# A change to a kernel

A Trainium2 kernel in raw Bass. Each change is traced through the code before it is run; then its result is given, and at the end why.

## The inputs

From the reference program:

~~~python
D_MODEL = 1024
BATCH = 1
SEQ = 256
DEPTH = 2
HEAD_DIM = 64
QBLOCK = 128
A_HEADS = 8
A_KV = 2
A_WINDOW = 128
B_HEADS = 8
B_KV = 2
CMP_BLOCK = 32
CMP_STRIDE = 16
CMP_HIDDEN = 128
SEL_BLOCK = 64
SEL_TOPN = 16
B_WINDOW = 512
SEL_QCHUNK = 16
C_HEADS = 8
BRANCH_WIDTH = 512
N_BRANCH = 3
REL_BUCKETS = 32
REL_MAX_DIST = 128
D_FF = 2816
FFN_RES = 0.5
N_SUB = 3
EPS = 1e-6
IN_WIDTH = (A_HEADS + 2 * A_KV) * HEAD_DIM + (B_HEADS + 6 * B_KV) * HEAD_DIM + 3 * B_HEADS + 3 * C_HEADS * HEAD_DIM + N_BRANCH * D_MODEL
kernel_name = "hybrid_gated_swa_nsa_stickbreak_macaron"
_drawn_inputs = setup_inputs
def setup_inputs(seed: int = 0) -> dict:
    key = jax.random.key(seed)
    ks = jax.random.split(key, 20)
    f32 = jnp.float32
    def nrm(k, shape, scale):
        return jax.random.normal(k, shape, f32) * scale
    D = D_MODEL
    return {
        "x": nrm(ks[0], (BATCH, SEQ, D), 1.0),
        "c": nrm(ks[1], (BATCH, D), 1.0),
        "rel_bias": nrm(ks[2], (REL_BUCKETS, A_HEADS + B_HEADS), 0.5),
        "ada_w": nrm(ks[3], (DEPTH, D, N_SUB * 3 * D), 0.5 * D ** -0.5),
        "ada_b": nrm(ks[4], (DEPTH, N_SUB * 3 * D), 0.02),
        "ln_pre": 1.0 + nrm(ks[5], (DEPTH, N_SUB, D), 0.02),
        "ln_post": 1.0 + nrm(ks[6], (DEPTH, N_SUB, D), 0.02),
        "ffn_w_gate": nrm(ks[7], (DEPTH, 2, D, D_FF), D ** -0.5),
        "ffn_w_up": nrm(ks[8], (DEPTH, 2, D, D_FF), D ** -0.5),
        "ffn_w_down": nrm(ks[9], (DEPTH, 2, D_FF, D), D_FF ** -0.5),
        "w_in": nrm(ks[10], (DEPTH, D, IN_WIDTH), D ** -0.5),
        "attn_sinks": nrm(ks[11], (DEPTH, A_HEADS), 1.0),
        "cmp_pos": nrm(ks[12], (DEPTH, 2, CMP_BLOCK, HEAD_DIM), 0.1),
        "cmp_w1": nrm(ks[13], (DEPTH, 2, CMP_BLOCK * HEAD_DIM, CMP_HIDDEN), (CMP_BLOCK * HEAD_DIM) ** -0.5),
        "cmp_w2": nrm(ks[14], (DEPTH, 2, CMP_HIDDEN, HEAD_DIM), CMP_HIDDEN ** -0.5),
        "w_branch": nrm(ks[15], (DEPTH, N_BRANCH, BRANCH_WIDTH, D), BRANCH_WIDTH ** -0.5),
        "w_out": nrm(ks[16], (DEPTH, D, D), D ** -0.5),
    }
def setup_inputs(seed=0):
    import zlib
    import numpy as np
    out = dict(_drawn_inputs(seed))
    spreads = {}
    factors = {'ln_pre': 4.462, 'ln_post': 5.434, 'attn_sinks': 5.002, 'cmp_pos': 4.661}
    for name, (base, spread) in spreads.items():
        noise = np.random.default_rng([zlib.crc32(name.encode()), seed]).standard_normal(out[name].shape)
        drawn = base * np.exp(spread * noise) if base else spread * noise
        out[name] = __import__('jax').numpy.asarray(drawn.astype(out[name].dtype))
    for name, factor in factors.items():
        out[name] = (out[name] * factor).astype(out[name].dtype)
    return out
~~~

## The kernel

This version passes the check below. Parts that the changes do not touch are left out, as marked.

~~~python
from contextlib import ExitStack
import concourse.bass as bass
from concourse import mybir
F32 = mybir.dt.float32
F32R = mybir.dt.float32r
ACT = mybir.ActivationFunctionType
ALU = mybir.AluOpType
AX = mybir.AxisListType
P = 128
D = 1024
S = 256
DEPTH = 2
DH = 64
HEADS = 8
HPG = 4
FF = 2816
NSUB = 3
CMP_BLOCK = 32
CMP_STRIDE = 16
NCMP = (S - CMP_BLOCK) // CMP_STRIDE + 1
IN_WIDTH = 6680
EPS = 1e-6
NEG = -1e30
KC = D // P
TOK = S // P
RING = 3
UNIT = 2048
LOADS = 2
FB = 256
FSTEPS = FF // FB
FFN_UNITS = 3 * FSTEPS
SUMS_AHEAD = 8
ADA_STEPS = 8
ADA_COLS = (4 * D, 3 * D)
MIX_ADA_LOAD = {15: 0, 20: 1, 21: 2, 24: 3, 25: 4, 27: 5, 28: 6, 29: 7}
MIX_ADA_SUM = {17: 0, 19: 1, 20: 2, 22: 3, 23: 4, 24: 5, 25: 6, 26: 7}
QKV_UNITS = 14
MIX_UNITS = QKV_UNITS + 3 * 6 + 4
LAYER_UNITS = 2 * FFN_UNITS + MIX_UNITS
GATE_COL = 2048
MERGE_COL = 3608
MOD = 3 * D
JOBS = ([("a", h) for h in range(HEADS)]
        + [(k, h) for h in range(HEADS) for k in ("slc", "win")]
        + [("c", h) for h in range(HEADS)])
NJ = len(JOBS)
def job_slots(step):
    if 3 <= step <= 6:
        first = 2 * (step - 3)
    elif 9 <= step <= 16:
        first = HEADS + 2 * (step - 9)
    elif 19 <= step <= 24:
        first = 3 * HEADS + 2 * (step - 19)
    else:
        return range(0)
    return range(first, first + 2)
def pair_done(n):
    kind, h = JOBS[n]
    if h % 2 == 0 or kind == "slc":
        return None
    return {"a": 0, "win": 4, "c": 8}[kind] + h // 2
def trunk_program(nc, A, out):
    ctx = ExitStack()
    with ctx:
        def sb(name, shape, dt=F32):
            return ctx.enter_context(nc.sbuf_tensor(name, shape, dt))
        def sem(name):
            return ctx.enter_context(nc.semaphore(name))
# ... lines 69 to 81 left out
        neg_tri = sb("neg_tri", [P, P])
        neg_ones = sb("neg_ones", [P, P])
        causal01 = sb("causal01", [P, 3 * P])
        causal_neg = sb("causal_neg", [P, 3 * P])
        cmp_neg = sb("cmp_neg", [P, TOK, NCMP])
        cmp_01 = sb("cmp_01", [P, TOK, NCMP])
# ... lines 88 to 91 left out
        sink = sb("sink", [P, DEPTH, HEADS])
# ... lines 93 to 111 left out
        AR = 15872
        arena = sb("arena", [P, AR])
        def region(at, *shape, parts=P):
            n = 1
            for d_ in shape:
                n *= d_
            v = arena[0:parts, at:at + n]
            if len(shape) == 2:
                return v.rearrange("p (a b) -> p a b", b=shape[1])
            if len(shape) == 3:
                return v.rearrange("p (a b c) -> p a b c", b=shape[1], c=shape[2])
            return v
# ... lines 124 to 131 left out
        SCR = AR - 2048
# ... lines 133 to 161 left out
        ps = ctx.enter_context(nc.psum_tensor("ps", [P, 8, 512], F32))
        GU, TB, MODB = 4, 6, 7
        QB, MB, SB, MID, OB = 0, 2, 4, 6, 7
        const_in = sem("const_in")
        ident_in = sem("ident_in")
        c_in = sem("c_in")
        flip_in = sem("flip_in")
        setup_in = [sem(f"setup_in{i}") for i in range(4)]
        x_in = sem("x_in")
        raw_full = [sem(f"raw_full{i}") for i in range(RING)]
# ... lines 172 to 254 left out
        def branch_in(i, c, ts=slice(0, S)):
            return act_hi[:, i % 2, c, ts], act_lo[:, i % 2, c, ts]
        def mods_before(l, s):
            return l * 4 * NSUB + (3, 9, 12, 15)[s]
        def h_part(half, t):
            return slice(0, P), slice(4 * half, 4 * half + 4), slice(t * P, t * P + P)
        def branch_out(it, t):
            return ps[:, (SB if it == 5 else QB) + t, :]
        OWN = 512
        class Own:
            def __init__(self, eng, s):
                self.eng, self.s, self.n, self.base = eng, s, 0, 0
            def end(self):
                assert self.n < OWN
                self.eng.sem_inc(self.s, OWN - self.n)
            def counted(self, ins):
                ins.then_inc(self.s, 1)
                self.n += 1
            def done(self, ins):
                self.counted(ins)
                self.eng.wait_ge(self.s, self.base + self.n)
        block = ctx.enter_context(nc.Block())
        def used(l, k):
            return l * LAYER_UNITS + k + RING + 1
        def unit_of(l, k):
            return l * LAYER_UNITS + k
        def ada_width(f):
            return ADA_COLS[f] // ADA_STEPS
        def ada_view(f, half):
            w = ada_width(f)
            at = 2 * MOD + half * 4 * w
            return arena[:, at:at + 4 * w].rearrange("p (c n) -> p c n", n=w)
        def ada_before(l, f, j):
            return (l * 2 + f) * KC * ADA_STEPS + (j - 1) * KC
        def unit_parts(k, l, j):
# ... lines 290 to 292 left out
            if 0 <= q < FFN_UNITS:
                kind, j = j
                if kind == "D":
                    rows = A["ffn_w_down"][l, f, bass.ds(j * FB, FB), :].rearrange("(c p) n -> p c n", p=P)
                    v = r.rearrange("p (c n) -> p c n", n=D)
                    return [(v[:, c], rows[:, c]) for c in range(2)]
                v = r.rearrange("p (c n) -> p c n", n=2 * FB)
                k0 = 0 if kind == "GA" else 4 * P
                return [(v[:, :, i * FB:(i + 1) * FB],
                         A[w][l, f, k0:k0 + 4 * P, bass.ds(j * FB, FB)].rearrange("(c p) n -> p c n", p=P))
                        for i, w in enumerate(("ffn_w_gate", "ffn_w_up"))]
            v_ = k - FFN_UNITS
            if v_ < QKV_UNITS:
                col = 256 * v_ if v_ < 8 else GATE_COL + 24 + 256 * (v_ - 8)
                v = r.rearrange("p (c n) -> p c n", n=256)
                src = A["w_in"][l, :, col:col + 256].rearrange("(c p) n -> p c n", p=P)
                return [(v[:, 4 * i:4 * i + 4], src[:, 4 * i:4 * i + 4]) for i in range(2)]
            v_ -= QKV_UNITS
            if v_ < 18:
                i, half, part = v_ // 6, v_ // 3 % 2, v_ % 3
                v = r.rearrange("p (c n) -> p c n", n=512)
                if part < 2:
                    c0 = MERGE_COL + i * D + half * 512
                    src = A["w_in"][l, part * 512:part * 512 + 512, c0:c0 + 512]
                else:
                    src = A["w_branch"][l, i, :, half * 512:half * 512 + 512]
                src = src.rearrange("(c p) n -> p c n", p=P)
                return [(v[:, 2 * e:2 * e + 2], src[:, 2 * e:2 * e + 2]) for e in range(2)]
            v_ -= 18
            rows = A["w_out"][l, v_ * 256:v_ * 256 + 256, :].rearrange("(c p) n -> p c n", p=P)
# ... lines 323 to 325 left out
        def _(sp):
            sp.dma_start(ident[:, :], A["k_ident"]).then_inc(ident_in, 16)
            sp.dma_start(arena[0:KC, 12288:12288 + P], A["c"].rearrange("b (c p) -> (b c) p", p=P)).then_inc(c_in, 16)
            sp.dma_start(buckets[0:33].rearrange("r a b -> r (a b)"), A["k_buckets"]).then_inc(setup_in[1], 16)
            sp.dma_start(rel[0:32], A["rel_bias"]).then_inc(setup_in[1], 16)
            def first_modulation(n):
                if n >= 4:
                    sp.wait_ge(ada_done, n - 3)
                b, k = n // KC, n % KC
                sp.dma_start(ada_raw[:, n % 4, :],
                             A["ada_w"][0, k * P:k * P + P, b * D:b * D + D]).then_inc(ada_full[n % 4], 16)
# ... lines 337 to 339 left out
            sp.dma_start(arena[0:48, 12416:12416 + P],
                         A["ln_pre"].rearrange("l s (c p) -> (l s c) p", p=P)).then_inc(setup_in[0], 16)
            sp.dma_start(arena[0:48, 12544:12544 + P],
                         A["ln_post"].rearrange("l s (c p) -> (l s c) p", p=P)).then_inc(setup_in[0], 16)
            sp.dma_start(arena[0:72, 12672:12672 + 2 * P].rearrange("r (l p) -> r l p", p=P),
                         A["ada_b"].rearrange("l (r p) -> r l p", p=P)).then_inc(setup_in[0], 16)
            sp.dma_start(arena[0:DH, 12928:12928 + 2 * DH].rearrange("r (l d) -> r l d", d=DH),
                         A["cmp_pos"].rearrange("l k j d -> (k j) l d")).then_inc(setup_in[0], 16)
            for n in range(4, 16):
                first_modulation(n)
            def load(l, k, j=None):
                sp.wait_ge(lo_ready, unit_of(l, k) + 1)
                for dst, src in unit_parts(k, l, j):
                    sp.dma_start(dst, src).then_inc(raw_full[k % RING], 16)
            def ffn(l, f):
                k0 = f * (FFN_UNITS + MIX_UNITS)
                load(l, k0, ("GA", 0))
                load(l, k0 + 1, ("GB", 0))
                def step(j, ada_1=None, ada_0=None):
                    for i, kind in enumerate(("GA", "GB", "D")):
                        sp.wait_ge(lo_ready, unit_of(l, k0 + i) + j * 3)
                        for dst, src in unit_parts(k0 + 2 + i, l, (kind, j - 1 if kind == "D" else j)):
                            sp.dma_start(dst, src).then_inc(raw_full[(k0 + 2 + i) % RING], 16)
                        if i == ada_1:
                            ada_load(j - 2, 1)
                        if i == ada_0:
                            ada_load(j - 1, 0)
                def ada_load(j, half):
                    if f == 0:
                        ada_half_load(j, half)
                    else:
                        with sp.If(l < DEPTH - 1):
                            ada_half_load(j, half)
                def ada_half_load(j, half):
                    w = ada_width(f)
                    lw, col = (l, MOD) if f == 0 else ((l + 1) % DEPTH, 0)
                    sp.wait_ge(ada_sums, ada_before(l, f, j) + 4 * half - 4 + SUMS_AHEAD)
                    sp.dma_start(ada_view(f, half),
                                 A["ada_w"][lw, 4 * P * half:4 * P * half + 4 * P, bass.ds(col + (j - 1) * w, w)]
                                 .rearrange("(c p) n -> p c n", p=P)).then_inc(ada_half[half], 16)
                step(1)
                sp.wait_ge(ada_done, 24)
                step(2, ada_0=2)
                with sp.Fori(3, ADA_STEPS + 2) as j:
                    step(j, ada_1=0, ada_0=2)
                step(ADA_STEPS + 2, ada_1=0)
                load(l, k0 + FFN_UNITS - 1, ("D", FSTEPS - 1))
            with sp.Fori(0, DEPTH) as l:
                ffn(l, 0)
                for v in range(MIX_UNITS):
                    if v == 3:
                        sp.wait_ge(rows_ps, l * 4 + 3)
                        for e in range(2):
                            rows = A["cmp_w1"][l, e].rearrange("(c p) h -> p c h", p=P)
                            for half in range(2):
                                cs = slice(8 * half, 8 * half + 8)
                                sp.dma_start(w1[:, e, cs], rows[:, cs]).then_inc(w1_in, 16)
                        for e in range(2):
                            sp.dma_start(w2k[:, e, :], A["cmp_w2"][l, 0]).then_inc(w1_in, 16)
                        sp.dma_start(w2v[:, :], A["cmp_w2"][l, 1]).then_inc(w1_in, 16)
                        sp.dma_start(g_raw[:, :, :], A["w_in"][l, :, GATE_COL:GATE_COL + 24].rearrange("(c p) n -> p c n", p=P)).then_inc(bg_in, 16)
                    load(l, FFN_UNITS + v)
                    if v in MIX_ADA_LOAD:
                        k = MIX_ADA_LOAD[v]
                        if k >= 2:
                            sp.wait_ge(mix_sums, l * KC + k - 1)
                        else:
                            sp.wait_ge(sc_done, l * NJ + (8, 24)[k])
                        sp.dma_start(mix_raw[k % 2], A["ada_w"][l, k * P:k * P + P, 2 * MOD + D:3 * MOD]).then_inc(mix_ada[k % 2], 16)
                ffn(l, 1)
            sp.wait_ge(x_done, DEPTH * NSUB * TOK + TOK)
            sp.dma_start(out[0].rearrange("(t p) d -> p t d", p=P), x[:, :, :]).then_inc(out_sem, 16)
            sp.wait_ge(out_sem, 16)
        @block.gpsimd
        def _(pool):
            pool.memset(sel[:, 0:31], 0.0)
            pool.memset(sel[:, 32:63], 0.0)
            pool.memset(sel[:, 31:32], 1.0).then_inc(setup_in[3], 1)
            pool.memset(neg_ones[:, :], -1.0).then_inc(setup_in[3], 1)
            pool.memset(eps_t[:, :], EPS).then_inc(setup_in[3], 1)
            pool.memset(hid_v[:, :, :, :], 0.0).then_inc(setup_in[3], 1)
            pool.memset(cmp_p[:, :, :], 0.0).then_inc(setup_in[3], 1)
            for n in range(16, 24):
                pool.wait_ge(ada_done, n - 3)
                k = n % KC
                pool.dma_start(ada_raw[:, n % 4, :], A["ada_w"][0, k * P:k * P + P, 2 * D:3 * D]).then_inc(ada_gate[n % 4], 16)
        @block.scalar
        def _(act):
            own = Own(act, act_own)
            def hi_parts(l, k):
                u = unit_of(l, k)
                act.wait_ge(raw_full[k % RING], l * (16 * LOADS * LAYER_UNITS // RING) + 16 * LOADS * (k // RING + 1) )
                act.wait_ge(unit_used, u + 1)
                act.activation(w_hi[:, k % RING, :], w_raw[:, k % RING, :], ACT.Copy).then_inc(hi_ready, 1)
            def rms_of_x(l, s, t):
                act.wait_ge(x_done, l * 6 + 2 * s + t + 1)
                own.done(act.activation(xs[:, t, :], x[:, t, :], ACT.Square, accum_out=stat[:, t:t + 1]))
                act.activation(stat[:, 2 + t:3 + t], stat[:, t:t + 1], ACT.Sqrt, scale=1.0 / D,
                               bias=eps_t[:, 0:1]).then_inc(xrms_done, 1)
            def rms_of_y(l, s, t):
                if t == 0:
                    act.wait_ge(y_half, l * NSUB + s + 1)
                else:
                    act.wait_ge(unit_used, used(l, (FFN_UNITS, FFN_UNITS + MIX_UNITS, LAYER_UNITS)[s] - 1))
                own.done(act.activation(junk.rearrange("p (a b) -> p a b", b=512), ps[:, 2 * t:2 * t + 2, :],
                                        ACT.Square, accum_out=stat[:, 4 + t:5 + t]))
                act.activation(stat[:, 6 + t:7 + t], stat[:, 4 + t:5 + t], ACT.Sqrt, scale=1.0 / D,
                               bias=eps_t[:, 0:1]).then_inc(yrms_done, 1)
            def split_h(l, s):
                for half in range(2):
                    act.wait_ge(h_ps, (l * NSUB + s) * 4 + 2 * half + 2)
                    for c in range(4):
                        kc = 4 * half + c
                        ins = act.activation(hbuf[:, kc, P:S], ps[:, 2 + half, c * P:c * P + P], ACT.Identity,
                                             scale=mod_a[:, s % 3, kc:kc + 1], bias=modc[:, s % 3, kc:kc + 1])
                    own.counted(ins)
                    part = h_part(half, 0)
                    act.wait_ge(h32_ready, (l * NSUB + s) * 2 + half + 1)
                    act.activation(h_hi[part], hbuf[part], ACT.Copy).then_inc(hhi_ready, 1)
                    part = h_part(half, 1)
                    act.wait_ge(act_own, own.base + own.n)
                    act.activation(h_hi[part], hbuf[part], ACT.Copy).then_inc(hhi_ready, 1)
            def sqrt_table():
                own.done(act.activation(jst[:, 0, 11:12], eps_t[:, 0:1], ACT.Sqrt))
            def boundary(l, s):
                sqrt_table()
                for t in range(TOK):
                    rms_of_y(l, s, t)
                for t in range(TOK):
                    rms_of_x(l, s + 1, t)
                act.wait_ge(mod_made, mods_before(l, s + 1))
                split_h(l, s + 1)
            def ffn(l, f):
# ... lines 473 to 489 left out
                    def units(i):
                        k = k0 + 3 + i
                        act.wait_ge(raw_full[k % RING], l * (16 * LOADS * LAYER_UNITS // RING) + j * (16 * LOADS) + 16 * LOADS * (k // RING + 1))
                        act.wait_ge(unit_used, unit_of(l, k) + j * 3 + 1)
                        act.activation(w_hi[:, k % RING, :], w_raw[:, k % RING, :], ACT.Copy).then_inc(hi_ready, 1)
                    step(j, 3 * j, units)
                def next_units(i):
                    if i == 2:
                        return
                    if f == 0:
                        hi_parts(l, k0 + FFN_UNITS + i)
                    else:
                        with act.If(l < DEPTH - 1):
                            hi_parts(l, LAYER_UNITS + i)
                step(FSTEPS - 1, 3 * FSTEPS - 3, next_units)
            def front(l, n):
# ... lines 506 to 519 left out
                if kind == "a":
                    act.activation(st[:, 6:8], st[:, 2:4], ACT.Exp, bias=sink[:, bass.ds(l, 1), h])
                act.activation(job_p[:, b, P:3 * P], job_s[:, b, P:3 * P], ACT.Exp, bias=st[:, 3:4],
                               accum_out=st[:, 5:6]).then_inc(front_done, 1)
            def back(l, n):
                b = n % 2
                if JOBS[n][0] == "c":
                    act.wait_ge(mask_done, l * HEADS + n - 24 + 1)
                    act.activation(job_t[:, b, :], job_t[:, b, :], ACT.Exp).then_inc(pt_ready, 1)
                    return
                act.wait_ge(mid_done, l * NJ + n + 1)
                if n >= 2:
                    act.wait_ge(pv_done, l * NJ + n - 1)
                act.activation(job_t[:, b, :], ps[:, MID, 0:3 * P], ACT.Copy).then_inc(pt_ready, 1)
            def pair_out(l, n):
                q = pair_done(n)
                if q is None:
                    return
                act.wait_ge(pv_done, l * NJ + n + 1)
                act.activation(branch_in(q // 4, q % 4)[0], ps[:, OB, 0:S], ACT.Copy).then_inc(y_hi, 1)
            def jobs(l, step):
                for n in job_slots(step):
                    if 4 <= n:
                        pair_out(l, n - 4)
                for n in job_slots(step):
                    if 2 <= n < NJ + 2:
                        back(l, n - 2)
                    if n < NJ:
                        front(l, n)
                    if n % 2 == 0 and n >= 3 * HEADS:
                        hi_parts(l, FFN_UNITS + step + 3)
                for n in job_slots(step):
                    if n < NJ and JOBS[n][0] == "c":
                        if n % 2 == 0:
                            act.wait_ge(act_own, own.base + own.n)
                        b = n % 2
                        act.activation(job_s[:, b, :], job_s[:, b, :], ACT.Ln, bias=1.0).then_inc(front_done, 1)
            act.wait_ge(setup_in[3], 5)
            act.wait_ge(setup_dve, 1)
            act.activation(c_act[:, :], stat[:, 8:16], ACT.Silu).then_inc(setup_in[3], 1)
            act.wait_ge(setup_dve, 3)
            act.dma_start(A["scratch"][:, :, :].rearrange("a h n -> h a n"), vec[0:8, :, 0:384]).then_inc(scratch_out, 16)
            act.dma_start(flip, A["k_flip"]).then_inc(flip_in, 16)
            act.wait_ge(scratch_out, 16)
            sc = A["scratch"]
            for i in range(2):
                act.dma_start(bias[:, HEADS * i:HEADS * i + HEADS, :],
                              bass.AP(tensor=sc.tensor, offset=i * 8 * 384, ap=[[1, P], [384, 8], [1, 256]])).then_inc(setup_in[2], 16)
            for dst, src in ((neg_tri, "k_negtri"), (causal01, "k_causal01"), (causal_neg, "k_causalneg")):
                act.dma_start(dst[:, :], A[src]).then_inc(const_in, 16)
            act.dma_start(cmp_neg[:, :, :], A["k_cmpneg"]).then_inc(const_in, 16)
            act.dma_start(cmp_01[:, :, :], A["k_cmp01"]).then_inc(const_in, 16)
            act.dma_start(sink[:, :, :].rearrange("p l h -> p (l h)"),
                          A["attn_sinks"].rearrange("l h -> (l h)").unsqueeze(0).to_broadcast([P, DEPTH * HEADS])).then_inc(const_in, 16)
            act.wait_ge(x_in, 16)
            sqrt_table()
            for t in range(TOK):
                rms_of_x(0, 0, t)
            for i in range(4):
                act.wait_ge(setup_pe, 9 + i)
                act.activation(bias[:, 4 * i:4 * i + 4, :].rearrange("p a b -> p (a b)").rearrange("p (a b) -> p a b", b=512),
                               ps[:, 4 + 2 * (i % 2):6 + 2 * (i % 2), :], ACT.Copy).then_inc(setup_act, 1)
            hi_parts(0, 0)
            hi_parts(0, 1)
            act.wait_ge(mod_made, mods_before(0, 0))
            split_h(0, 0)
            hi_parts(0, 2)
            own.end()
            with act.Fori(0, DEPTH) as l:
                own.n, own.base = 0, l * OWN + OWN
                ffn(l, 0)
                boundary(l, 0)
                hi_parts(l, FFN_UNITS + 2)
                act.wait_ge(const_in, 6 * 16)
                for v in range(MIX_UNITS):
                    if v < QKV_UNITS:
                        if v not in (2, 5, 6, 7):
                            act.wait_ge(unit_used, used(l, FFN_UNITS + v))
                            bank = ps[:, QB + v % 2, :]
                            if v in (0, 1, 3, 4, 8, 9):
                                dst = {0: aq, 1: aq, 3: bq, 4: bq, 8: cq, 9: cq}[v]
                                b0 = {0: 0, 1: 2, 3: 0, 4: 2, 8: 0, 9: 2}[v]
                                act.activation(dst[:, b0:b0 + 2, :], bank.rearrange("p (a b) -> p a b", b=S),
                                               ACT.Copy, scale=DH ** -0.5).then_inc(q_out_act, 1)
                            elif v in (10, 11):
                                act.activation(ck[:, 2 * (v - 10):2 * (v - 10) + 2, :],
                                               bank.rearrange("p (a b) -> p a b", b=S), ACT.Copy).then_inc(q_out_act, 1)
                            else:
                                act.activation(cv[:, :, 256 * (v - 12):256 * (v - 12) + 256].rearrange("p t (a b) -> p t a b", b=P),
                                               bank.rearrange("p (a t b) -> p t a b", a=2, b=P), ACT.Copy).then_inc(q_out_act, 1)
                    if v == 5:
                        act.wait_ge(bg_in, l * 16 + 16)
                        act.activation(g_hi[:, :, :], g_raw[:, :, :], ACT.Copy).then_inc(bg_hi, 1)
                    if v == 6:
                        act.wait_ge(hid_ps, l + 1)
                        act.activation(hid_rows, ps[0:2 * NCMP, MB, 0:2 * P].rearrange("n (k h) -> n k h", k=2),
                                       ACT.Gelu_apprx_tanh).then_inc(hid_ready, 1)
                    if v == 7:
                        act.wait_ge(bg_ps, l + 1)
# ... lines 619 to 637 left out
                    if v in (30, 32):
                        for q in range(2):
                            act.wait_ge(m_ps, l * 4 + (v - 30) + q + 1)
                            dst = act_hi[:, 1, 2 * q:2 * q + 2, :] if v == 30 else h_hi[:, 4 + 2 * q:6 + 2 * q, :]
                            act.activation(dst, ps[:, MID + q, :].rearrange("p (a b) -> p a b", b=S),
                                           ACT.Copy).then_inc(mhi_ready, 1)
                    if v < MIX_UNITS - 1 and not any(n >= 3 * HEADS for n in job_slots(v)):
                        hi_parts(l, FFN_UNITS + v + 3)
                boundary(l, 1)
                hi_parts(l, FFN_UNITS + MIX_UNITS + 2)
                ffn(l, 1)
                before = own.n
                with act.If(l < DEPTH - 1):
                    boundary(l, 2)
                    own.end()
                    hi_parts(l, LAYER_UNITS + 2)
            own.n, own.base = before, DEPTH * OWN
            sqrt_table()
            for t in range(TOK):
                rms_of_y(DEPTH - 1, 2, t)
        @block.vector
        def _(dve):
            own = Own(dve, dve_own)
            mods = Own(dve, mod_made)
            def lo_parts(l, k):
                u = unit_of(l, k)
                dve.wait_ge(hi_ready, u + 1)
                dve.tensor_tensor(w_lo[:, k % RING, :], w_raw[:, k % RING, :], w_hi[:, k % RING, :].bitcast(F32),
                                  ALU.subtract).then_inc(lo_ready, 1)
            def rows_out(n, r):
                dve.wait_ge(rows_ps, n)
                dve.tensor_copy(rows[0:r, :], ps[0:r, MODB, 0:P]).then_inc(rows_ready, 1)
            def shift(l, s, at):
                c0 = (l * NSUB + s) * 24
                mods.counted(dve.tensor_tensor(modc[:, s, 0:KC], ps[:, MODB, 256 + at:256 + at + KC], adab_t[:, bass.ds(c0, KC)], ALU.add))
            def gain(l, s, at):
                c0 = (l * NSUB + s) * 24 + KC
                g0 = (l * NSUB + s) * KC
                mods.done(dve.tensor_tensor(modc[:, s, KC:2 * KC], ps[:, MODB, 256 + at:256 + at + KC], adab_t[:, bass.ds(c0, KC)], ALU.add))
                mods.counted(dve.scalar_tensor_tensor(out=mod_a[:, s, :], in0=modc[:, s, KC:2 * KC], scalar=1.0,
                                                  in1=ln_t[:, 0, bass.ds(g0, KC)], op0=ALU.add, op1=ALU.mult))
            def gate(l, s, at):
                c0 = (l * NSUB + s) * 24 + 2 * KC
                g0 = (l * NSUB + s) * KC
                mods.done(dve.tensor_tensor(mod_g[:, s, :], ps[:, MODB, 256 + at:256 + at + KC], adab_t[:, bass.ds(c0, KC)], ALU.add))
                dve.scalar_tensor_tensor(out=mod_g[:, s, :], in0=mod_g[:, s, :],
                                         scalar=1.0 if s == 1 else 0.5,
                                         in1=ln_t[:, 1, bass.ds(g0, KC)], op0=ALU.mult, op1=ALU.mult).then_inc(mod_ready, 1)
            def gate_turned(s, n):
                dve.wait_ge(gt_ps, n)
                dve.tensor_copy(gt[:, s % 2, :], ps[0:KC, MODB, 384:512]).then_inc(gt_ready, 1)
            def scale_x(l, s, t):
                dve.wait_ge(xrms_done, (l * NSUB + s) * 2 + t + 1)
                own.done(dve.reciprocal(stat[:, t:t + 1], stat[:, 2 + t:3 + t]))
                dve.tensor_scalar(out=xs[:, t, :], in0=x[:, t, :], scalar1=stat[:, t:t + 1], scalar2=None,
                                  op0=ALU.mult).then_inc(xs_ready, 1)
# ... lines 694 to 707 left out
            def gate_copy(l, s):
                dve.wait_ge(g_ps, l * NSUB + s + 1)
                own.counted(dve.tensor_copy(gate_sb, ps[:, GU:GU + 2, :]))
            def residual(l, s, t):
                dve.wait_ge(yrms_done, (l * NSUB + s) * 2 + t + 1)
                own.done(dve.reciprocal(stat[:, 4 + t:5 + t], stat[:, 6 + t:7 + t]))
                own.done(dve.scalar_tensor_tensor(out=xs[:, t, :].rearrange("p (a b) -> p a b", b=512),
                                                  in0=ps[:, 2 * t:2 * t + 2, :], scalar=stat[:, 4 + t:5 + t],
                                                  in1=gate_sb, op0=ALU.mult, op1=ALU.mult))
                dve.tensor_tensor(x[:, t, :], x[:, t, :], xs[:, t, :], ALU.add).then_inc(x_done, 1)
            def boundary(l, s):
                for t in range(TOK):
                    residual(l, s, t)
                for t in range(TOK):
                    scale_x(l, s + 1, t)
                dve.wait_ge(mod_made, mods_before(l, s + 1))
                split_h(l, s + 1)
            def ffn(l, f):
# ... lines 726 to 741 left out
                def first_gate(i):
                    if f == 0 and i < 2:
                        with dve.If(l < 1):
                            for n in range(16 + 4 * i, 20 + 4 * i):
                                first_sum(n)
                    if f == 0 and i == 1:
                        rows_out(l * 4 + 2, KC)
                    if f == 0 and i == 2:
                        dve.wait_ge(cols_ps, l * 4 + 2)
                        gate(l, 0, 0)
                    if f == 0 and i == 3:
                        gate_turned(0, l * 3 + 1)
                first_gate(0)
                step(0, lambda i: lo_parts(l, k0 + 3 + i), lambda i: first_gate(i) if i else None)
                def loop_step(j, ada):
                    def units(i):
                        k = k0 + 3 + i
                        dve.wait_ge(hi_ready, unit_of(l, k) + j * 3 + 1)
                        dve.tensor_tensor(w_lo[:, k % RING, :], w_raw[:, k % RING, :], w_hi[:, k % RING, :].bitcast(F32),
                                          ALU.subtract).then_inc(lo_ready, 1)
                    def sums(pair):
                        if ada and f == 0:
                            ada_sum(j, pair)
                        elif ada:
                            with dve.If(l < DEPTH - 1):
                                ada_sum(j, pair)
                    step(j, units, sums)
                def ada_sum(j, pair):
                    w = ada_width(f)
                    acc = ada_acc[:, bass.ds((j - 1) * w, w)]
                    half = pair // 2
                    src = ada_view(f, half)
                    if pair % 2 == 0:
                        dve.wait_ge(ada_half[half], ((l * 2 + f) * ADA_STEPS + j) * 16)
                    for c in (2 * (pair % 2), 2 * (pair % 2) + 1):
                        k = 4 * half + c
                        if k == 0:
                            ins = dve.tensor_scalar(out=acc, in0=src[:, c], scalar1=c_act[:, k:k + 1], scalar2=None, op0=ALU.mult)
                        else:
                            dve.wait_ge(ada_sums, ada_before(l, f, j) + k + SUMS_AHEAD)
                            ins = dve.scalar_tensor_tensor(out=acc, in0=src[:, c], scalar=c_act[:, k:k + 1], in1=acc,
                                                           op0=ALU.mult, op1=ALU.add)
                        ins.then_inc(ada_sums, 1)
# ... lines 785 to 788 left out
                def next_units(i):
                    if i == 2:
                        return
                    if f == 0:
                        lo_parts(l, k0 + FFN_UNITS + i)
                    else:
                        with dve.If(l < DEPTH - 1):
                            lo_parts(l, LAYER_UNITS + i)
                def modulation(i):
# ... lines 798 to 810 left out
                    if i in (2, 3):
                        with dve.If(l < DEPTH - 1):
                            if i == 2:
                                rows_out(l * 4 + 5, 16)
                            else:
                                dve.wait_ge(cols_ps, l * 4 + 5)
                                shift((l + 1) % DEPTH, 0, 0)
                                gain((l + 1) % DEPTH, 0, KC)
                step(FSTEPS - 1, next_units, modulation)
            def front(l, n):
# ... lines 821 to 824 left out
                st = jst[:, b, :]
                row = bias[:, h if kind == "a" else HEADS + h, :]
                dve.wait_ge(sc_done, l * NJ + n + 1)
                dve.tensor_tensor(job_s[:, b, 0:P], ps[:, SB + b, 0:P], row[:, P:2 * P], ALU.add)
# ... lines 829 to 833 left out
                if kind == "a":
                    dve.tensor_scalar(out=st[:, 2:4], in0=st[:, 0:2], scalar1=sink[:, bass.ds(l, 1), h], scalar2=-1.0,
                                      op0=ALU.max, op1=ALU.mult).then_inc(s_ready, 1)
                else:
                    dve.tensor_scalar(out=st[:, 2:4], in0=st[:, 0:2], scalar1=-1.0, scalar2=None,
                                      op0=ALU.mult).then_inc(s_ready, 1)
            def middle(l, n):
# ... lines 841 to 844 left out
                if kind == "c":
# ... lines 846 to 850 left out
                    dve.wait_ge(s_read, l * NJ + n + 1)
                    dve.tensor_tensor(job_p[:, b, :], job_p[:, b, :], causal01[:, :], ALU.mult).then_inc(p_ready, 1)
                    return
                if kind == "a":
                    own.done(dve.tensor_tensor(st[:, 4:6], st[:, 4:6], st[:, 6:8], ALU.add))
                own.done(dve.reciprocal(st[:, 8:10], st[:, 4:6]))
                if kind != "a":
                    c0 = HEADS * (1 if kind == "slc" else 2) + h
                    own.done(dve.tensor_tensor(st[:, 8:10], st[:, 8:10], bgate[:, :, c0], ALU.mult))
                dve.tensor_scalar(out=job_p[:, b, 0:P], in0=job_p[:, b, 0:P], scalar1=st[:, 8:9], scalar2=None, op0=ALU.mult)
                dve.tensor_scalar(out=job_p[:, b, P:3 * P], in0=job_p[:, b, P:3 * P], scalar1=st[:, 9:10], scalar2=None,
                                  op0=ALU.mult).then_inc(p_ready, 1)
            def mask(l, n):
                dve.wait_ge(mid_done, l * NJ + n + 1)
                dve.wait_ge(pv_done, l * NJ + n - 1)
                dve.tensor_tensor(job_t[:, n % 2, :], ps[:, MID, 0:3 * P], causal_neg[:, :], ALU.add).then_inc(mask_done, 1)
            def pair_out(l, n):
                q = pair_done(n)
                if q is None:
                    return
                dve.wait_ge(y_hi, l * 12 + q + 1)
                hi, lo = branch_in(q // 4, q % 4)
                dve.tensor_tensor(lo, ps[:, OB, 0:S], hi.bitcast(F32), ALU.subtract).then_inc(y_lo, 1)
# ... lines 874 to 891 left out
            dve.tensor_copy(stat[:, 8:16], ps[:, 0, 0:KC]).then_inc(setup_dve, 1)
            dve.wait_ge(setup_in[1], 32)
            dve.memset(rel[32:33], 1.0).then_inc(setup_dve, 1)
            dve.wait_ge(setup_pe, 2)
            dve.tensor_copy(vec[0:8, :, 0:384], ps[0:8, 2:4, 0:384]).then_inc(setup_dve, 1)
            dve.wait_ge(setup_in[3], 6)
            def first_sum(n):
                b, k = n // KC, n % KC
# ... lines 900 to 936 left out
            with dve.Fori(0, DEPTH) as l:
# ... lines 938 to 942 left out
                lo_parts(l, FFN_UNITS + 2)
                dve.wait_ge(const_in, 6 * 16)
                for v in range(MIX_UNITS):
                    if v in (2, 5, 6, 7):
# ... lines 947 to 991 left out
                    if v == 9:
# ... lines 993 to 1003 left out
                        own.done(dve.tensor_reduce(cst[:, 0, :], cp, axis=AX.X, op=ALU.max))
                        dve.tensor_tensor(cp, cp, cst[:, 0, :].unsqueeze(2).to_broadcast([P, 16, NCMP]), ALU.subtract).then_inc(cs_ready, 1)
                        dve.wait_ge(cexp_done, l + 1)
                        for g in range(2):
# ... lines 1008 to 1019 left out
                        own.done(ins)
                        dve.tensor_tensor(cp, cp, cst[:, 2, :].unsqueeze(2).to_broadcast([P, 16, NCMP]), ALU.mult).then_inc(cp_ready, 1)
                    if 14 <= v < 32 and (v - 14) % 3 == 2:
                        it = (v - 14) // 3
# ... lines 1024 to 1080 left out
        def _(pe):
            def three(out_, lhs, rhs, first, last):
                (lh, ll), (rh, rl) = lhs, rhs
                pe.matmul(out_, lh, rh, start=first, stop=False, skip_group_check=True)
                pe.matmul(out_, lh, rl, start=False, stop=False, skip_group_check=True)
                return pe.matmul(out_, ll, rh, start=False, stop=last, skip_group_check=True)
            def w_part(k, width):
                s = k % RING
                return (w_hi[:, s, :].rearrange("p (c n) -> p c n", n=width),
                        w_lo[:, s, :].rearrange("p (c n) -> p c n", n=width))
            def sum_rows(src, n, halfway=None):
                for i in range(n):
                    if halfway and 2 * i == n:
                        halfway()
                    ins = pe.matmul(ps[0:n, MODB, 0:P], sel[:, 31 - i:31 - i + n], src[:, i * P:i * P + P],
                                    start=i == 0, stop=i == n - 1)
                ins.then_inc(rows_ps, 1)
            def turn_rows(n, r):
                pe.wait_ge(rows_ready, n)
                pe.matmul(ps[:, MODB, 256:256 + r], rows[0:r, :], ident[0:r, 0:r], start=True, stop=True).then_inc(cols_ps, 1)
            def gate_row(s, n):
                pe.wait_ge(mod_ready, n)
                pe.transpose(ps[0:KC, MODB, 384:512], mod_g[:, s, :], ident[:, :]).then_inc(gt_ps, 1)
            def h_columns(l, s):
                for half in range(2):
                    for t in range(TOK):
                        if half == 0:
                            pe.wait_ge(xs_ready, (l * NSUB + s) * 2 + t + 1)
                        for c in range(4):
                            kc = 4 * half + c
                            ins = pe.transpose(ps[:, 2 * t + half, c * P:c * P + P], xs[:, t, kc * P:kc * P + P], ident[:, :])
                        ins.then_inc(h_ps, 1)
            def wait_h(l, s, c, t):
                if c % 4 == 0:
                    pe.wait_ge(hlo_ready, (l * NSUB + s) * 4 + 2 * (c // 4) + t + 1)
            def gate_rows_out(l, s):
                pe.wait_ge(gt_ready, l * NSUB + s + 1)
                for c in range(KC):
                    ins = pe.matmul(ps[:, GU + c // 4, (c % 4) * P:(c % 4) * P + P],
                                    ident[0:KC, c:c + 1].to_broadcast([KC, P]), gt[:, s % 2, :], start=True, stop=True)
                ins.then_inc(g_ps, 1)
# ... lines 1122 to 1124 left out
                def wait_unit(k, j):
                    pe.wait_ge(lo_ready, unit_of(l, k) + 3 * j + RING + 1)
# ... lines 1127 to 1143 left out
                def turn(j):
                    pe.wait_ge(act_done, 2 * (n + j) + 2)
                    for c in range(2):
                        for t in range(TOK):
                            ins = pe.transpose(ps[:, TB, c * S + t * P:c * S + t * P + P], ffn_a[:, t, c * P:c * P + P], ident[:, :])
                    ins.then_inc(at_ps, 1)
# ... lines 1150 to 1199 left out
            def front(l, n):
# ... lines 1201 to 1210 left out
                S_ = ps[:, SB + b, :]
# ... lines 1212 to 1220 left out
            def middle(l, n):
# ... lines 1222 to 1226 left out
                if n >= 1:
                    if JOBS[n - 1][0] == "c":
                        pe.wait_ge(mask_done, l * HEADS + n - 24)
                    else:
                        pe.wait_ge(pt_ready, l * NJ + n)
                M_ = ps[:, MID, :]
                if kind == "c":
                    q, k = cq[hs, h // 2, :], ck[hs, h // 2, :]
                    L = job_p[:, b, :]
# ... lines 1236 to 1245 left out
            def values(l, n):
# ... lines 1247 to 1254 left out
                O = ps[po:po + DH, OB, :]
# ... lines 1256 to 1268 left out
            def jobs(l, step):
                for n in job_slots(step):
                    if 4 <= n:
                        values(l, n - 4)
                for n in job_slots(step):
                    if 2 <= n < NJ + 2:
                        middle(l, n - 2)
                    if n < NJ:
                        front(l, n)
            pe.sem_inc(unit_used, RING)
            pe.wait_ge(ident_in, 16)
            pe.wait_ge(c_in, 16)
            pe.wait_ge(setup_in[3], 5)
            pe.transpose(ps[:, 0, 0:KC], arena[0:KC, 12288:12288 + P], ident[0:KC, 0:KC]).then_inc(setup_pe, 1)
            pe.wait_ge(setup_dve, 2)
# ... lines 1284 to 1286 left out
            ins.then_inc(setup_pe, 1)
            pe.wait_ge(setup_in[0], 64)
            for i in range(2):
                pe.transpose(ps[:, 1, 64 * i:64 * i + 48], arena[0:48, 12416 + P * i:12416 + P * i + P], ident[0:48, 0:48]).then_inc(setup_pe, 1)
# ... lines 1291 to 1295 left out
            pe.wait_ge(flip_in, 16)
            pe.wait_ge(setup_in[2], 32)
            for i in range(4):
                if i >= 2:
# ... lines 1300 to 1309 left out
            with pe.Fori(0, DEPTH) as l:
                ffn(l, 0)
                h_columns(l, 1)
                pe.wait_ge(const_in, 6 * 16)
                for v in range(MIX_UNITS):
                    k = FFN_UNITS + v
# ... lines 1316 to 1466 left out
    before = (p[:, None] < p[None, :]).astype(np.float32)
    one = np.ones((P, P), np.float32)
# ... lines 1469 to 1485 left out
def kernel(x, c, rel_bias, ada_w, ada_b, ln_pre, ln_post, ffn_w_gate, ffn_w_up, ffn_w_down,
# ... lines 1487 to 1495 left out
    arrays, A = {}, {}
    for name, a in {**given, **constants()}.items():
        a = np.ascontiguousarray(a)
        arrays["in_" + name] = a
        A[name] = nc.dram_tensor("in_" + name, a.shape, mybir.dt.from_np(a.dtype), kind="ExternalInput").ap()
    A["scratch"] = nc.dram_tensor("bias_scratch", (2, 8, 384), F32, kind="Internal").ap()
    out = nc.dram_tensor("out", (1, S, D), F32, kind="ExternalOutput").ap()
# ... lines 1503 to 1505 left out
~~~

## The check

Each version is built for the chip and then run in the instruction-level simulator with its race detector on. The run must end, and the outputs must be finite and agree with the reference within bounds. A version can fail by a data race, a semaphore race, a deadlock, NaN or inf, wrong values, a read of memory that it has not written, or a refusal by the build. The simulator fills memory that was never written with NaN and refuses most reads of bytes that still belong to an earlier tile.

## Change 1, to the kernel above

~~~diff
--- before.py
+++ after.py
@@ -564,7 +564,7 @@
             sc = A["scratch"]
             for i in range(2):
                 act.dma_start(bias[:, HEADS * i:HEADS * i + HEADS, :],
-                              bass.AP(tensor=sc.tensor, offset=i * 8 * 384, ap=[[1, P], [384, 8], [1, 256]])).then_inc(setup_in[2], 16)
+                              bass.AP(tensor=sc.tensor, offset=i * 8 * 384 + P - 1, ap=[[-1, P], [384, 8], [1, 256]])).then_inc(setup_in[2], 16)
             for dst, src in ((neg_tri, "k_negtri"), (causal01, "k_causal01"), (causal_neg, "k_causalneg")):
                 act.dma_start(dst[:, :], A[src]).then_inc(const_in, 16)
             act.dma_start(cmp_neg[:, :, :], A["k_cmpneg"]).then_inc(const_in, 16)
~~~

### Trace

1. The diff has one hunk. In the scalar queue, the two loads from DRAM `scratch` into `bias[:, HEADS * i:HEADS * i + HEADS, :]` change their source pattern. The offset goes from `i * 8 * 384` to `i * 8 * 384 + P - 1`, and the outer step from `[1, P]` to `[-1, P]`. The destination, `setup_in[2]` and its increment of 16 stay.

2. Bounds. `scratch` is `(2, 8, 384)`, 6144 elements. For i = 0, partition 0, head 0 reads 127..382, partition 64 reads 63..318, and partition 127 reads 0..255. For i = 1, head 7, partition 0, the start is 3072 + 127 + 2688 = 5887, and the last element is 6142. The lowest address for i = 1 is 3072. Does any row leave its own 384 entries? No: offsets inside a row span 0..382, the same as 0..127 + 255 before.

3. Were those bytes written? `vec[0:8, :, 0:384]` goes to scratch with `scratch_out` += 16, and `act.wait_ge(scratch_out, 16)` precedes both loads. All 384 columns of both halves are written by `dve.tensor_copy(vec[0:8, :, 0:384], ...)`, awaited by `setup_dve` 3. The Trainium skill's page on DMA says the full 16 means all data has landed, so the reads are covered.

4. Counts. Two loads give `setup_in[2]` = 32, and PE has `pe.wait_ge(setup_in[2], 32)`. No partial value of that semaphore is awaited in the printed lines, so reversing the row order changes no ordering.

5. Is a step of -1 legal? It lies in the DRAM side's outer dimension; the innermost step remains 1, so each (partition, head) is still one contiguous run of 256 values. The SBUF side still steps partitions in dim 0. Outer sizes are 128 on both sides, which gives k = 16. The Trainium skill does not say that a DMA rejects a negative DRAM step. A refusal cannot be derived here, though the question is not fully settled by a rule either.

6. What consumes the loaded bias? Before the change, the load gives raw[p, h, j] = S[h, p + j], S being a row of scratch. The scalar queue also loads `flip` from `A["k_flip"]`. PE waits `flip_in` 16 and then `setup_in[2]` 32, and runs a loop of four; the scalar engine then copies PSUM pairs back over `bias[:, 4 * i:4 * i + 4, :]` after `setup_pe` 9 + i. The PE lines of that loop and the body of `constants` are left out. The waits, the name `flip` and the copy back over the same buffer show that the loaded bias passes through the flip matrix.

7. Which orientation do the readers need? `front` adds `row[:, P:2 * P]` to the scores of the first token block, row p being query p and column j - 128 being key j - 128. A relative bias depends on distance d = p - (j - 128) = 128 + p - j. A table index constant along d must contain j - p: S[127 - p + j] = S[255 - d] has this form, S[p + j] does not. So the old raw load was the mirrored one, and the flip over partitions turned it into S[127 - p + j].

8. After the change, the raw load is already S[127 - p + j]. The flip is untouched: its DMA, `flip_in`, PE waits, and scalar copies all remain. It sends partition p to 127 - p, giving S[p + j]. At p = 0, j = 128 the index is 128 where 255 (distance 0) is wanted. At p = 64, j = 192 it is 256, a negative distance (-1), again instead of 255. At p = 127, j = 255 it is 382, instead of 255.

9. How large is the effect? `rel` has an extra row 32 set to 1.0, and `buckets` has 33 rows, which suggests the additive mask is carried in this table; its values are left out. Under that reading query 0 sees future keys (128..255 all are valid distances) and query 127 of block 0 loses all but key 0. Even without the mask, the biases have scale 0.5 and land at wrong distances for all `a`, `slc` and `win` jobs in both layers.

10. Could it turn to NaN instead? Every table entry is written and `NEG` is a finite -1e30. Row p of block 0 covers indices 128 + p..255 + p, which always include 255, distance 0, so no row is masked whole. The maximum is subtracted before Exp, so the sums stay positive and finite.

11. Weighing: bounds, counts and write order close. The double reversal is certain on every schedule and gives finite, wrong attention biases. The residual doubts are the unseen flip product and a builder objection to the negative step. The forecast is wrong values.

Verdict before the run: it gives wrong values (chance of passing: 4 in 100).

### Result

The version was refused by the build.

~~~text
ValueError: I-1228: neuron-cc cannot compile the DMA traced at kernel.py:566. Its source access pattern on bias_scratch is [[-1, 128], [384, 8], [1, 256]] ([step, count] in elements, after Bass reshaped it to match the other side), starting at element 127. Dim 0 has a step of -1, and only a later dim may step backwards through DRAM. Issue one DMA for each step of dim 0, or copy in forward order and reorder afterwards (a matmul with a flipped identity reverses the partitions of finite values).
  line 1504, in kernel: return run_bass_kernel_spmd(nc, [arrays], core_ids=[0]).results[0]["out"]
~~~

## Trying a fix

The message refuses the load into `bias`: its source on `bias_scratch` is [[-1, 128], [384, 8], [1, 256]] from element 127. Dim 0 steps by -1, which only a later DRAM dim may do. The changed `ap=[[-1, P], ...]` set this off. The destination puts partitions in dim 0, so a reversed load needs one DMA per partition, and `setup_in[2]` must then be awaited at its new total. Refusal also hid a second fault: the scalar engine copies PSUM back over `bias`, where PE has likely reversed partitions with `flip`; two reversals restore the mirrored order. Those PE lines are left out, so the matrix loaded into `flip` should become the identity. Reversing after a forward load would undo the change.

~~~diff
--- before.py
+++ after.py
@@ -560,10 +560,10 @@
             act.wait_ge(setup_dve, 3)
             act.dma_start(A["scratch"][:, :, :].rearrange("a h n -> h a n"), vec[0:8, :, 0:384]).then_inc(scratch_out, 16)
-            act.dma_start(flip, A["k_flip"]).then_inc(flip_in, 16)
+            act.dma_start(flip, A["k_ident"]).then_inc(flip_in, 16)
             act.wait_ge(scratch_out, 16)
             sc = A["scratch"]
-            for i in range(2):
-                act.dma_start(bias[:, HEADS * i:HEADS * i + HEADS, :],
-                              bass.AP(tensor=sc.tensor, offset=i * 8 * 384 + P - 1, ap=[[-1, P], [384, 8], [1, 256]])).then_inc(setup_in[2], 16)
+            for p in range(P):
+                act.dma_start(bias[p:p + 1, 0:2 * HEADS, :],
+                              bass.AP(tensor=sc.tensor, offset=P - 1 - p, ap=[[1, 1], [384, 2 * HEADS], [1, 256]])).then_inc(setup_in[2], 16)
             for dst, src in ((neg_tri, "k_negtri"), (causal01, "k_causal01"), (causal_neg, "k_causalneg")):
                 act.dma_start(dst[:, :], A[src]).then_inc(const_in, 16)
@@ -1295,5 +1295,5 @@
                              ident[0:DH, 0:DH]).then_inc(setup_pe, 1)
             pe.wait_ge(flip_in, 16)
-            pe.wait_ge(setup_in[2], 32)
+            pe.wait_ge(setup_in[2], 16 * P)
             for i in range(4):
                 if i >= 2:
~~~

Every source step is now positive. Partition p reads 256 values from 127 - p in each of the 16 scratch rows, whose pitch stays 384 across both halves. PE waits for 128 * 16 = 2048, the full total, and the identity product keeps that order. The risks are a wait on `setup_in[2]` or another use of `flip` in left-out lines, the now unused `k_flip`, and 128 queued transfers. A pass is likely. Chance of passing: 84 in 100.

The patched version passed the check.

The run confirms that the per-partition load builds and that the values come right with `k_ident` in `flip`; the patched version was not run on a chip. It cures the refusal and keeps the reversed load, at 128 DMAs in place of two. The `flip` product stays, now without a reversal. The `k_ident` hunk rested on left-out PE lines, and no run tested it alone.

## Why change 1 failed

The deciding rule comes from the build's message: a DMA's source may not step backwards through DRAM in dim 0. It is applied to the access pattern, before any value or semaphore counts. Before the change the load ran forward, and `flip` stood between the raw `bias` and its readers. The rule for the second fault is that two reversals cancel, so only one of the load and `flip` may reverse; the passing run agrees, though none ran both.

On a chip. The build refuses this version, so no program exists and nothing reaches a chip.

The trace in hindsight. Step 5 went wrong. It asked the right question, "Is a step of -1 legal?", then leaned on "the innermost step remains 1" and left the matter as a residual doubt. Contiguous runs of 256 do not decide whether dim 0 may step backwards. The printed code gave a hint: it loads forward with `[1, P]` and also fetches `A["k_flip"]`, a detour that one negative step would have made needless. That points to a restriction on the direct form without stating it.

Step 11 then ranked wrong values first, although a refusal precedes every value. The double reversal of steps 6 to 8 is a second fault as far as the printed lines go. The patched version passes with the reversed load and the identity in `flip`, which supports the orientation found in step 7. The reversed load together with `k_flip` was never run, and the PE product is left out, so its wrong values remain inferred. The counts in steps 2 and 4 hold.

To carry over. When a change gives a hand-built DRAM access pattern of a DMA a negative step, check which dimension carries it before working out the values: this build refuses it in dim 0. A forward load followed by a flip matrix is a hint that the direct form may be barred.
